# A change to a kernel

A Trainium2 kernel in raw Bass. Each change is traced through the code before it is run; then its result is given, and at the end why.

## The inputs

From the reference program:

~~~python
D_MODEL = 1024
BATCH = 1
SEQ = 1024
DEPTH = 2
GRID_W = 64
CTX_LEN = 256
Q_BLOCK = 128
ROPE_BASE = 10000.0
RMS_EPS = 1e-6
LN_EPS = 1e-5
MLA_HEADS = 8
MLA_Q_LORA = 384
MLA_KV_LORA = 256
MLA_NOPE = 64
MLA_ROPE = 32
MLA_V = 64
MLA_QK = MLA_NOPE + MLA_ROPE
MLA_SCALE = MLA_QK ** -0.5
HEAD_DIM = 64
GQA_HEADS = 8
GQA_KV_HEADS = 2
GQA_GROUP = GQA_HEADS // GQA_KV_HEADS
GQA_SCALE = HEAD_DIM ** -0.5
MIX_WIDTH = MLA_HEADS * MLA_V + GQA_HEADS * HEAD_DIM
IN_SPLITS = (MLA_Q_LORA,
             MLA_Q_LORA + MLA_KV_LORA,
             MLA_Q_LORA + MLA_KV_LORA + MLA_ROPE,
             MLA_Q_LORA + MLA_KV_LORA + MLA_ROPE + GQA_HEADS * HEAD_DIM,
             MLA_Q_LORA + MLA_KV_LORA + MLA_ROPE + (GQA_HEADS + GQA_KV_HEADS) * HEAD_DIM)
IN_COLS = MLA_Q_LORA + MLA_KV_LORA + MLA_ROPE + (GQA_HEADS + 2 * GQA_KV_HEADS) * HEAD_DIM
N_GROUPS = 4
EXPERTS_PER_GROUP = 8
N_EXPERTS = N_GROUPS * EXPERTS_PER_GROUP
TOP_K = 2
D_FF_EXPERT = 512
MOE_BLOCK = 128
def setup_inputs(seed: int = 0) -> dict:
    key = jax.random.key(seed)
    ks = jax.random.split(key, 26)
    f32 = jnp.float32
    L, D = DEPTH, D_MODEL
    def nrm(k, shape, scale):
        return jax.random.normal(k, shape, f32) * scale
    return {
        "x": nrm(ks[0], (BATCH, SEQ, D), 1.0),
        "c": nrm(ks[1], (BATCH, D), 1.0),
        "ctx": nrm(ks[2], (BATCH, CTX_LEN, D), 1.0),
        "c_ctx": nrm(ks[3], (D,), 1.0),
        "w_ada": nrm(ks[4], (L, D, 6 * D), D ** -0.5),
        "b_ada": nrm(ks[5], (L, 6 * D), 0.02),
        "w_in": nrm(ks[6], (L, D, IN_COLS), D ** -0.5),
        "g_q_a": 1.0 + nrm(ks[7], (L, MLA_Q_LORA), 0.02),
        "w_q_b": nrm(ks[8], (L, MLA_Q_LORA, MLA_HEADS * MLA_QK), MLA_Q_LORA ** -0.5),
        "g_kv_a": 1.0 + nrm(ks[9], (L, MLA_KV_LORA), 0.02),
        "w_kv_b": nrm(ks[10], (L, MLA_KV_LORA, MLA_HEADS * (MLA_NOPE + MLA_V)), MLA_KV_LORA ** -0.5),
        "g_gqa_q": 1.0 + nrm(ks[11], (L, HEAD_DIM), 0.02),
        "g_gqa_k": 1.0 + nrm(ks[12], (L, HEAD_DIM), 0.02),
        "w_o": nrm(ks[13], (L, MIX_WIDTH, D), MIX_WIDTH ** -0.5 * BETA),
        "ln1_g": 1.0 + nrm(ks[14], (L, D), 0.02),
        "ln1_b": nrm(ks[15], (L, D), 0.02),
        "w_router_grp": nrm(ks[16], (L, D, N_GROUPS), D ** -0.5),
        "b_router_grp": nrm(ks[17], (L, N_GROUPS), 0.01),
        "w_router_exp": nrm(ks[18], (L, D, N_EXPERTS), D ** -0.5),
        "b_router_exp": nrm(ks[19], (L, N_EXPERTS), 0.01),
        "w_gate": nrm(ks[20], (L, N_EXPERTS, D, D_FF_EXPERT), D ** -0.5),
        "w_up": nrm(ks[21], (L, N_EXPERTS, D, D_FF_EXPERT), D ** -0.5),
        "w_down": nrm(ks[22], (L, N_EXPERTS, D_FF_EXPERT, D), D_FF_EXPERT ** -0.5 * BETA),
        "ln2_g": 1.0 + nrm(ks[23], (L, D), 0.02),
        "ln2_b": nrm(ks[24], (L, D), 0.02),
    }
def setup_inputs(seed=0):
    import zlib
    import numpy as np
    out = dict(_drawn_inputs(seed))
    spreads = {}
    factors = {'ctx': 4.284,
     'g_q_a': 8.0,
     'g_kv_a': 8.0,
     'g_gqa_q': 8.0,
     'g_gqa_k': 8.0,
     'b_router_grp': 8.0,
     'b_router_exp': 6.266}
    for name, (base, spread) in spreads.items():
        noise = np.random.default_rng([zlib.crc32(name.encode()), seed]).standard_normal(out[name].shape)
        drawn = base * np.exp(spread * noise) if base else spread * noise
        out[name] = __import__('jax').numpy.asarray(drawn.astype(out[name].dtype))
    for name, factor in factors.items():
        out[name] = (out[name] * factor).astype(out[name].dtype)
    return out
~~~

## The kernel

This version passes the check below. Parts that the changes do not touch are left out, as marked.

~~~python
import numpy as np
import concourse.bass as bass
from concourse import mybir
from contextlib import ExitStack, contextmanager
F32 = mybir.dt.float32
I32 = mybir.dt.int32
F32R = mybir.dt.float32r
ALU = mybir.AluOpType
ACT = mybir.ActivationFunctionType
AX = mybir.AxisListType
P = 128
D = 1024
# ... lines 13 to 15 left out
KC = D // P
# ... lines 17 to 31 left out
G_ALL = H_GQA + H_KV
Z_V = Z_G + G_ALL * HD
Z_ALL = Z_V + H_KV * HD
NGRP, PER, NE, TOPK, FF = 4, 8, 32, 2, 512
# ... lines 36 to 39 left out
AD_N, AD_Q, AD_K, AD_BUF = 1024, 256, 2, 4
# ... lines 41 to 46 left out
        self.eng, self.sem, self.base, self.n = eng, sem, 0, 0
# ... lines 48 to 66 left out
def projections(nc, A, S, C, R, layer):
# ... lines 68 to 70 left out
    with ExitStack() as cx:
        new_semaphore = cx.enter_context(semaphores(nc))
        def sb(name, shape, dt=F32):
            return cx.enter_context(nc.sbuf_tensor(f"{name}{layer}", shape, dt))
        def sem(name, start=1):
            return new_semaphore(f"{name}{layer}", start)
# ... lines 77 to 84 left out
        hT = sb("hT", [P, KC, P])
# ... lines 86 to 89 left out
        rstd = sb("rstd", [P, 2 + G_ALL])
# ... lines 91 to 108 left out
        tp = [cx.enter_context(nc.psum_tensor(f"tp{b}_{layer}", [P, 4, P], F32)) for b in range(2)]
# ... lines 110 to 121 left out
        else:
# ... lines 123 to 134 left out
            gate_loaded, late_gate = sem("gate_loaded", 0), sem("late_gate", 0)
            y_first, y_used, c_step, mv_ready = sem("y_first"), sem("y_used"), sem("c_step"), sem("mv_ready")
            c_rstd, c_centered, x_ready, x_stored = sem("c_rstd"), sem("c_centered"), sem("x_ready"), sem("x_stored")
            c_veps, c_used = sem("c_veps"), sem("c_used")
        w_loaded, x_loaded, z_loaded = sem("w_loaded"), sem("x_loaded"), [sem(f"z_loaded{n}", 0) for n in range(3)]
        prep = sem("prep", 0)
        t_full, freed, hi_done = sem("t_full"), [sem("freed0"), sem("freed1")], sem("hi_done")
# ... lines 142 to 147 left out
        block = cx.enter_context(nc.Block())
# ... lines 149 to 157 left out
        def _(sp):
# ... lines 159 to 221 left out
        def _(pool):
            def gather(t):
                pool.dma_start(cy[:, :, :], S["y_s"].rearrange("(t p k) n -> t p k n", p=P, k=TOPK)[t]).then_inc(y_loaded, 16)
            def spread(t):
                pool.wait_ge(mv_ready, t + 2)
                nc.gpsimd.tensor_tensor(cveps[:, :], cmv[:, 1:2], C["eps"][:, 15:16], ALU.add).then_inc(c_veps, 1)
                pool.wait_ge(c_veps, t + 2)
                nc.gpsimd.tensor_tensor(crstd[:, :], cveps[:, :], C["mhalf"][:, 0:1], ALU.pow).then_inc(c_rstd, 1)
            if not first_layer:
                gather(0)
            if first_layer:
# ... lines 233 to 237 left out
                bias = A["b_ada"].rearrange("l n -> (l n)").rearrange("(i j n) -> j i n", j=4, n=AD_Q)
# ... lines 239 to 253 left out
            def norm(t):
                pool.wait_ge(norm_in, t + 2)
                pool.wait_ge(act_step, 2 * t + 3)
                nc.gpsimd.tensor_tensor(ms[:, :], ms[:, :], C["eps"][:, 0:2 + G_ALL], ALU.add).then_inc(eps_added, 1)
                pool.wait_ge(eps_added, t + 2)
                nc.gpsimd.tensor_tensor(rstd[:, :], ms[:, :], C["mhalf"][:, 0:2 + G_ALL], ALU.pow).then_inc(norm_out, 1)
# ... lines 260 to 286 left out
        def _(act):
            def part_a1(t, g):
                act.wait_ge(t_full, g + 2)
                act.wait_ge(z_full, 3 * t + 1)
                for k in range(4):
                    ins = nc.scalar.activation(hT[:, k, :], tp[0][:, k, :], ACT.Identity,
                                               bias=modt[:, bass.ds(t, 1), 0, k:k + 1].rearrange("p a b -> p (a b)"),
                                               scale=modt[:, bass.ds(t, 1), 1, k:k + 1].rearrange("p a b -> p (a b)"))
# ... lines 295 to 307 left out
            def first_y(t):
                act.wait_ge(y_loaded, 16 * (t + 1))
                act.wait_ge(y_used, t + 1)
                nc.scalar.activation(cv[:, :], cy[:, 0, :], ACT.Copy,
                                     scale=R["wt"][:, 0, bass.ds(t, 1)]).then_inc(y_first, 1)
# ... lines 313 to 320 left out
            def part_a2(t):
# ... lines 322 to 329 left out
                nc.scalar.activation(qa[:, 0:3, :].rearrange("p a n -> p (a n)"), z[:, 0:QLORA], ACT.Copy,
                                     scale=rstd[:, 0:1])
                nc.scalar.activation(qa[:, 3:5, :].rearrange("p a n -> p (a n)"), z[:, QLORA:Z_KR], ACT.Copy,
                                     scale=rstd[:, 1:2]).then_inc(qa_ready, 1)
# ... lines 334 to 429 left out
        def _(dve):
# ... lines 431 to 537 left out
            def ad_take(step):
# ... lines 539 to 541 left out
                row = ad_row[:, bass.ds(step, 1), :].rearrange("p a n -> p (a n)")
# ... lines 543 to 612 left out
        def _(pe):
# ... lines 614 to 721 left out
def attention(nc, S, C, layer):
    G0 = H_MLA // 2
    first_layer = layer < DEPTH - 1
    U = []
# ... lines 726 to 728 left out
        for half in range(2):
            U.append((pair, CT + half * LT // 2, LT // 2, NT))
    LATENT = [u for u in range(len(U)) if U[u][3] == NT]
# ... lines 732 to 734 left out
    def place(u):
# ... lines 736 to 753 left out
    begun = [(v, s) for v in early for s in range(2 * U[v][2])] + [(LATENT[1], s) for s in range(2)]
# ... lines 755 to 778 left out
    with ExitStack() as cx:
        new_semaphore = cx.enter_context(semaphores(nc))
        def sb(n, shape, dt=F32):
            return cx.enter_context(nc.sbuf_tensor(f"at_{n}{layer}", shape, dt))
        def sem(n):
            return new_semaphore(f"at_{n}{layer}", 0)
# ... lines 785 to 802 left out
        k_loaded, g_loaded, v_loaded = [[sem(f"k_loaded{s}{x}") for x in range(2)] for s in range(2)], [sem(f"g_loaded{x}") for x in range(2)], sem("v_loaded")
# ... lines 804 to 808 left out
        r_full, den_taken, inv_done, ot_ready, o_stored = sem("r_full"), sem("den_taken"), sem("inv_done"), sem("ot_ready"), [sem(f"o_stored{s}") for s in range(2)]
        block = cx.enter_context(nc.Block())
# ... lines 811 to 830 left out
        def _(sp):
# ... lines 832 to 877 left out
        def _(pe):
# ... lines 879 to 981 left out
        def _(act):
# ... lines 983 to 1012 left out
            nc.scalar.activation(kl[HD:HD + 1, :, :].rearrange("p h n -> p (h n)"),
                                 ones[HD:HD + 1, :].to_broadcast([1, H_KV * NT * P]), ACT.Copy).then_inc(ones_set, 1)
# ... lines 1015 to 1027 left out
        def _(dve):
# ... lines 1029 to 1032 left out
            def accumulate(u, k):
# ... lines 1034 to 1037 left out
                if k == 1:
                    if u >= 2:
                        dve.wait_ge(r_full, u - 1)
# ... lines 1041 to 1061 left out
            dve.wait_ge(r_full, u + 1)
# ... lines 1063 to 1071 left out
        def _(pool):
            pool.wait_ge(k_loaded[0][1], 16)
            pool.wait_ge(q_loaded[2][1], 16)
            pool.dma_start(va[:, :, :], S["v_s"].rearrange("(t p) n -> p t n", p=P)).then_inc(v_loaded, 16)
            pool.dma_start(kg[:, :, :].bitcast(F32), S["k_gqa"][:, 0:H_KV, :]).then_inc(g_loaded[0], 16)
            pool.dma_start(kl[0:HD, :, :].bitcast(F32), S["k_gqa"][0:HD, H_KV:2 * H_KV, :]).then_inc(g_loaded[1], 16)
            for u in range(len(U) - 1):
                nq, s = U[u][2] * P, u % 2
                n = 2 * nq // RC
                pool.wait_ge(den_taken, u + 1)
                for h in range(2):
                    pool.dma_start(S["den_s"][s:s + 1, h * nq:(h + 1) * nq], den[VD * h:VD * h + 1, s, 0:nq]).then_inc(den_kept, 16)
                pool.wait_ge(den_kept, 32 * (u + 1))
                pool.dma_start(dc[0:n, s, :], S["den_s"][s, 0:2 * nq].rearrange("(p b) -> p b", b=RC)).then_inc(dc_loaded, 16)
                pool.wait_ge(inv_done, u + 1)
                pool.dma_start(S["inv_s"][s, 0:2 * nq].rearrange("(p b) -> p b", b=RC), rc[0:n, s, :]).then_inc(r_kept, 16)
                pool.wait_ge(r_kept, 16 * (u + 1))
                if u >= 2:
                    pool.wait_ge(ot_ready, u - 1)
                for h in range(2):
                    pool.dma_start(rinv[VD * h:VD * h + VD, s, 0:nq], S["inv_s"][s, h * nq:(h + 1) * nq].partition_broadcast(VD)).then_inc(r_spread, 16)
                pool.wait_ge(r_spread, 32 * (u + 1))
                if u >= 2:
                    pool.wait_ge(o_stored[s], 16 * (u // 2))
                nc.gpsimd.tensor_tensor(ot[:, s, 0:U[u][2], :].rearrange("p a n -> p (a n)"), raw[:, s, 0:nq],
                                        rinv[:, s, 0:nq], ALU.mult).then_inc(ot_ready, 1)
def norm_steps(nc, dve, ch, u, stats, mv, rs_wait, gain, bias, out, filler):
# ... lines 1099 to 1102 left out
    rstd = rs_wait(nc.vector.bn_aggr(mv[:, :], stats[:, :, :]))
    ch.link(nc.vector.tensor_scalar(u[:, :], u[:, :], mv[:, 0:1], rstd, ALU.subtract, ALU.mult))
    ch.link(nc.vector.tensor_tensor(u[:, :], u[:, :], gain, ALU.mult))
    return nc.vector.tensor_tensor(out, u[:, :], bias, ALU.add)
def pool_rstd(nc, pool, C, mv, veps, rstd, mv_ready, eps_done, rstd_ready, t):
    pool.wait_ge(mv_ready, t + 2)
# ... lines 1109 to 1115 stand in the diff
    streams = (0, 1) if n_ctx else (1,)
    NR = NGRP + NE
    WP = 4
    PK = KC // WP
    name = f"{layer}"
    with ExitStack() as cx:
        new_semaphore = cx.enter_context(semaphores(nc))
        def sb(n, shape, dt=F32):
            return cx.enter_context(nc.sbuf_tensor(f"mr_{n}_{name}", shape, dt))
        def sem(n):
            return new_semaphore(f"mr_{n}_{name}", 0)
# ... lines 1127 to 1131 left out
        bc = sb("bc", [P, 2, 3, D])
        ln = sb("ln", [P, 2, D])
# ... lines 1134 to 1139 left out
        x1 = sb("x1", [P, D])
        hs = sb("hs", [P, D])
        h = sb("h", [P, D])
        hT = sb("hT", [P, KC, P])
        stats = sb("stats", [P, 2, 6])
# ... lines 1145 to 1163 stand in the diff
            return ap.rearrange("(t p) n -> t p n", p=P)[t + first]
        @block.sync
        def _(sp):
            def load(t):
                sp.dma_start(ot[:, t % 2], S["o_s"][t + first]).then_inc(o_loaded[t % 2], 16)
            load(0)
            for p in range(WP):
# ... lines 1171 to 1176 stand in the diff
        @block.gpsimd
        def _(pool):
            def rows(part, n, done):
                c0 = layer * 6 * D + part * D
                for stream in streams:
                    pool.dma_start(bc[:, stream, n, :], S["ada"][stream, c0:c0 + D].partition_broadcast(P)).then_inc(done, 16)
            rows(2, 0, gate_loaded)
            pool.dma_start(ln[:, 0, :], A["ln1_g"][layer].partition_broadcast(P)).then_inc(v_loaded, 16)
            pool.dma_start(ln[:, 1, :], A["ln1_b"][layer].partition_broadcast(P)).then_inc(v_loaded, 16)
            rows(4, 2, v_loaded)
            rows(3, 1, v_loaded)
            pool.dma_start(w_r[:, :, 0:NGRP], A["w_router_grp"][layer].rearrange("(p a) n -> p a n", a=KC)).then_inc(v_loaded, 16)
            pool.dma_start(w_r[:, :, NGRP:NR], A["w_router_exp"][layer].rearrange("(p a) n -> p a n", a=KC)).then_inc(v_loaded, 16)
            pool.dma_start(b_r[:, 0:NGRP], A["b_router_grp"][layer].partition_broadcast(P)).then_inc(v_loaded, 16)
            pool.dma_start(b_r[:, NGRP:NR], A["b_router_exp"][layer].partition_broadcast(P)).then_inc(v_loaded, 16)
            for t in range(n_tiles):
                pool.wait_ge(mv_ready, t + 1)
# ... lines 1194 to 1201 stand in the diff
                act.wait_ge(o_loaded[t % 2], 16 * (t // 2 + 1))
                if t >= 2:
                    act.wait_ge(mix_full, 2 * (t - 1))
# ... lines 1205 to 1211 stand in the diff
                else:
                    src = row(S["x_s"], t)
                act.dma_start(xt[:, :], src).then_inc(x_loaded, 16)
            load_x(0)
            take_o(0)
            for p in range(WP):
                part = slice(p * PK, (p + 1) * PK)
                act.wait_ge(w_loaded[p], 16)
                nc.scalar.activation(wh[:, part, :], w_o[:, part, :], ACT.Copy).then_inc(wh_done, 1)
            take_o(1)
            for t in range(n_tiles):
                if t > 0:
# ... lines 1224 to 1238 stand in the diff
        @block.tensor
        def _(pe):
            def product(t, n, k):
                out, cols = mps[t % 2][:, n * 512:(n + 1) * 512], slice(n * 512, (n + 1) * 512)
# ... lines 1243 to 1245 left out
            def half(t, n):
                for k in range(KC):
                    ins = product(t, n, k)
                ins.then_inc(mix_full, 1)
            def turn(t):
# ... lines 1251 to 1263 stand in the diff
                    ins = nc.tensor.matmul(rp[:, 0:NR], hT[:, k, :], w_r[:, k, :], start=(k == 0), stop=(k == KC - 1))
                ins.then_inc(r_full, 1)
# ... lines 1266 to 1273 left out
            for t in range(1, n_tiles):
# ... lines 1275 to 1279 left out
                half(t, 0)
                if t == 2:
                    pe.wait_ge(v_loaded, 16 * V_LOADS)
                if t >= 2:
                    route(t - 2)
                half(t, 1)
            for t in range(n_tiles - 2, n_tiles):
                turn(t)
                route(t)
        @block.vector
        def _(dve):
# ... lines 1291 to 1299 stand in the diff
            def norm(t):
                stream = 0 if t < n_ctx else 1
                for n in range(2):
                    dve.wait_ge(mix_full, 2 * t + n + 1)
                    nc.vector.tensor_tensor(u[:, n * 512:(n + 1) * 512], mps[t % 2][:, n * 512:(n + 1) * 512],
                                            bc[:, stream, 0, n * 512:(n + 1) * 512], ALU.mult).then_inc(gated, 1)
                dve.wait_ge(gated, 2 * t + 2)
                dve.wait_ge(x_loaded, 16 * (t + 1))
# ... lines 1308 to 1311 left out
                dve.wait_ge(stats_done, 2 * t + 2)
                nc.vector.memset(filler[:, :], 0.0)
# ... lines 1314 to 1353 stand in the diff
    MAXB = nt
    with ExitStack() as cx:
        new_semaphore = cx.enter_context(semaphores(nc))
        def sb(n, shape, dt=F32):
# ... lines 1358 to 1364 stand in the diff
        m2 = sb("m2", [P, nt])
        q = sb("q", [P, nt])
# ... lines 1367 to 1376 left out
        before = sb("before", [P, nt + 1, NE])
# ... lines 1378 to 1392 left out
        nobody = sb("nobody", [P, nj])
        ids = cx.enter_context(nc.psum_tensor(f"rt_ids{layer}", [P, 512], F32))
# ... lines 1395 to 1407 stand in the diff
            nc.scalar.activation(ex[:, :, :], ex[:, :, :], ACT.Exp).then_inc(exps, 1)
            act.wait_ge(shifted, 3)
            nc.scalar.activation(e2[:, :], e2[:, :], ACT.Exp).then_inc(exps, 1)
        @block.tensor
        def _(pe):
            pe.wait_ge(cnt_ready, 2)
            nc.tensor.matmul(pp[:, 0:(nt + 1) * NE], C["ones"][:, :], before[:, :, :].rearrange("p t e -> p (t e)"), start=True, stop=False)
            nc.tensor.matmul(pp[:, 0:nt * NE], C["tri"][:, :], cnt[:, :, :].rearrange("p t e -> p (t e)"), start=False, stop=True).then_inc(prefix_done, 1)
            pe.wait_ge(slots_ready, 2)
            for k in range(TOPK):
                for t in range(nt):
                    ins = nc.tensor.matmul(ids[:, 0:nj], at_slot[:, k, t, :], in_step[:, k, t, :],
                                           start=(k == 0 and t == 0), stop=(k == TOPK - 1 and t == nt - 1))
            ins.then_inc(ids_done, 1)
        @block.vector
        def _(dve):
# ... lines 1424 to 1427 left out
            def first_equal(out, x, mx, rev, n):
                rr = r[:, :, 0:n]
                ch.link(V.tensor_tensor(rr, x, wide(mx, n), ALU.is_equal))
                ch.link(V.tensor_tensor(rr, rr, rev.unsqueeze(1).to_broadcast([P, nt, n]), ALU.mult))
                ch.link(V.tensor_reduce(q[:, :], rr, AX.X, ALU.max))
# ... lines 1433 to 1439 stand in the diff
            ch.link(V.tensor_tensor(sel[:, :, :, :], le, ohg[:, :, :].unsqueeze(3).to_broadcast([P, nt, NGRP, PER]), ALU.mult))
            ch.link(V.tensor_reduce(leg[:, :, :], sel[:, :, :, :].rearrange("p t g x -> p t x g"), AX.X, ALU.add))
            ch.link(V.tensor_reduce(m1[:, :], leg[:, :, :], AX.X, ALU.max))
            first_equal(oh[0][:, :, :], leg[:, :, :], m1[:, :], T["rev"][:, :], PER)
            ch.link(V.scalar_tensor_tensor(leg[:, :, :], oh[0][:, :, :], -BIG, leg[:, :, :], ALU.mult, ALU.add))
            ch.link(V.tensor_reduce(m2[:, :], leg[:, :, :], AX.X, ALU.max))
            V.tensor_tensor(e2[:, :], m2[:, :], m1[:, :], ALU.subtract).then_inc(shifted, 1)
            first_equal(oh[1][:, :, :], leg[:, :, :], m2[:, :], T["rev"][:, :], PER)
# ... lines 1448 to 1462 left out
            ch.link(V.tensor_tensor(R["wt"][:, 0, 0:nt], m[:, :], pstar[:, :], ALU.mult))
            ch.link(V.tensor_tensor(R["wt"][:, 1, 0:nt], R["wt"][:, 0, 0:nt], e2[:, :], ALU.mult))
# ... lines 1465 to 1471 left out
            ch.link(V.tensor_tensor(b3, nbk[:, :].unsqueeze(1).to_broadcast([P, NE, NE]), T["upto"][:, :, :], ALU.mult))
# ... lines 1473 to 1485 left out
            ch.link(V.tensor_tensor(again[:, :], T["step_no"][:, 0:nj], filled.to_broadcast([P, nj]), ALU.is_lt))
            b2 = again[:, :].rearrange("p (j s) -> p s j", s=2)[:, 0, :]
            ch.link(V.tensor_reduce(steps_half[:, :], b2, AX.X, ALU.add))
            ch.link(V.scalar_tensor_tensor(first[:, :], T["odd"][:, 0:nj], steps_half[:, 0:1], T["half"][:, 0:nj], ALU.mult, ALU.add))
            ch.link(V.tensor_tensor(again[:, :], T["step_no"][:, 0:nj], filled.to_broadcast([P, nj]), ALU.is_ge))
# ... lines 1491 to 1495 left out
            V.tensor_tensor(in_step[:, :, :, :], in_step[:, :, :, :],
                            T["row"][:, :, t0:NT].unsqueeze(3).to_broadcast([P, TOPK, nt, nj]), ALU.mult).then_inc(slots_ready, 1)
# ... lines 1498 to 1510 left out
            dve.wait_ge(ids_done, 2)
# ... lines 1512 to 1514 left out
def experts(nc, A, S, C, R, layer):
# ... lines 1516 to 1521 left out
    with ExitStack() as cx:
        new_semaphore = cx.enter_context(semaphores(nc))
        def sb(n, shape, dt=F32):
            return cx.enter_context(nc.sbuf_tensor(f"ex_{n}{layer}", shape, dt))
        def sem(n, start=1):
            return new_semaphore(f"ex_{n}{layer}", start)
# ... lines 1528 to 1539 left out
        tx = [cx.enter_context(nc.psum_tensor(f"ex_tx{b}_{layer}", [P, 4, P], F32)) for b in range(2)]
# ... lines 1541 to 1545 left out
        x_loaded = [sem(f"x_loaded{u}", 0) for u in range(2)]
# ... lines 1547 to 1552 left out
        block = cx.enter_context(nc.Block(no_gpsimd_drain=True))
# ... lines 1554 to 1556 left out
        def _(pool):
# ... lines 1558 to 1585 left out
        def _(sp):
            n = filled(sp)
            for b in range(nb):
                u = b % 2
                with sp.If(b < n):
                    for p in range(PIECES):
                        sp.wait_ge(raw_full[u][p], 16 * (b // 2 + 2))
                    sp.wait_ge(x_loaded[u], 16 * (b // 2 + 2))
                    sp.wait_ge(y_stored[u], 16 * (b // 2 + 1))
                    sp.sem_inc(y_left, 1)
        @block.tensor
        def _(pe):
# ... lines 1598 to 1659 left out
        def _(act):
            def take_x(b, k):
                act.wait_ge(x_turned, 2 * b + k + 2)
                nc.scalar.activation(xh[:, 4 * k:4 * k + 4, :], tx[k][:, :, :], ACT.Copy).then_inc(xh_done, 1)
            def high(u, p, loads, used):
# ... lines 1665 to 1668 left out
                nc.scalar.activation(wh[:, q], wr[:, u, p], ACT.Copy).then_inc(hi_done, 1)
            def take_h(b, k):
                act.wait_ge(h_turned, 2 * b + k + 2)
                nc.scalar.activation(hh[:, 2 * k:2 * k + 2, :], th[k][:, 0:2, :], ACT.Copy).then_inc(hh_done, 1)
            def out(b, u, m):
                act.wait_ge(y_full, 2 * b + m + 2)
                nc.scalar.activation(y[:, u, m * 512:(m + 1) * 512], yp[:, m * 512:(m + 1) * 512], ACT.Copy).then_inc(y_out, 1)
# ... lines 1676 to 1704 left out
        def _(dve):
            def rest_x(b, k):
                dve.wait_ge(xh_done, 2 * b + k + 2)
                nc.vector.tensor_tensor(xl[:, 4 * k:4 * k + 4, :], tx[k][:, :, :], xh[:, 4 * k:4 * k + 4, :].bitcast(F32),
                                        ALU.subtract).then_inc(xl_done, 1)
            def rest_h(b, k):
                dve.wait_ge(hh_done, 2 * b + k + 2)
                nc.vector.tensor_tensor(hl[:, 2 * k:2 * k + 2, :], th[k][:, 0:2, :], hh[:, 2 * k:2 * k + 2, :].bitcast(F32),
                                        ALU.subtract).then_inc(hl_done, 1)
            def low(b, u, p):
                q = (2 * u + p) % 4
                dve.wait_ge(hi_done, PIECES * b + p + 2)
                nc.vector.tensor_tensor(wl[:, q], wr[:, u, p], wh[:, q].bitcast(F32), ALU.subtract).then_inc(lo_done, 1)
# ... lines 1718 to 1741 left out
def combine(nc, A, S, C, R, layer, out):
    t0 = CT
    nt = NT - t0
    with ExitStack() as cx:
        new_semaphore = cx.enter_context(semaphores(nc))
        def sb(n, shape):
            return cx.enter_context(nc.sbuf_tensor(f"cb_{n}{layer}", shape, F32))
        def sem(n):
            return new_semaphore(f"cb_{n}{layer}", 0)
        y = sb("y", [P, nt, TOPK, D])
        x = sb("x", [P, nt, D])
        bc = sb("bc", [P, 3, D])
# ... lines 1754 to 1756 left out
        x2 = sb("x2", [P, 2, D])
        stats = sb("stats", [P, 2, 2, 6])
# ... lines 1759 to 1771 stand in the diff
            def spread(t):
                pool.wait_ge(mv_ready, t + 1)
# ... lines 1774 to 1792 stand in the diff
            for t in range(nt):
                sp.dma_start(y[:, t], ys[t + t0]).then_inc(y_loaded[t], 16)
            for t in range(nt):
                sp.wait_ge(x2_ready, t + 1)
                sp.dma_start(out[0].rearrange("(t p) n -> t p n", p=P)[t], x2[:, t % 2, :]).then_inc(out_stored[t % 2], 16)
            for b in range(2):
                sp.wait_ge(out_stored[b], 16 * (nt // 2))
        @block.scalar
        def _(act):
            def first_row(t):
                act.wait_ge(y_loaded[t], 16)
# ... lines 1804 to 1815 stand in the diff
            act.dma_start(bc[:, 0, :], S["ada"][1, c0:c0 + D].partition_broadcast(P)).then_inc(gate_loaded, 16)
            act.dma_start(bc[:, 1, :], A["ln2_g"][layer].partition_broadcast(P)).then_inc(norm_loaded, 16)
# ... lines 1818 to 1836 stand in the diff
                dve.wait_ge(gated, t + 1)
                dve.wait_ge(x_loaded[t], 16)
                nc.vector.scalar_tensor_tensor(w, x[:, t, :], ALPHA, w, ALU.mult, ALU.add).then_inc(added, 1)
                dve.wait_ge(added, t + 1)
                for n in range(2):
                    nc.vector.bn_stats(stats[:, t % 2, n, :], u[:, t % 2, n * 512:(n + 1) * 512]).then_inc(stats_done, 1)
# ... lines 1843 to 1856 stand in the diff
    def dram(name, shape):
        S[name] = nc.dram_tensor(name, shape, F32, kind="Internal").ap()
    dram("x_s", [NT * P, D])
    dram("h_s", [NT * P, D])
    dram("o_s", [NT, P, KC, P])
    dram("ada", [2, DEPTH * 6 * D])
    dram("q_mla", [NT, 2, QK, H_MLA, P])
    dram("q_gqa", [NT, P, H_GQA, P])
    dram("k_mla", [2, QK, H_MLA, NT * P])
    dram("k_gqa", [P, 2 * H_KV, NT * P])
    dram("v_s", [NT * P, (H_MLA + H_KV) * VD])
    dram("y_s", [NT * P * TOPK, D])
    dram("den_s", [2, 2 * 512])
    dram("inv_s", [2, 2 * 512])
    with ExitStack() as cx:
        C = {k: cx.enter_context(nc.sbuf_tensor(f"c_{k}", list(consts[k].shape), F32)) for k in CONSTS}
        C["dram"] = consts
        R = {"lg": cx.enter_context(nc.sbuf_tensor("logits", [P, NT, NGRP + NE], F32)),
             "wt": cx.enter_context(nc.sbuf_tensor("weights", [P, TOPK, NT], F32)),
             "src": cx.enter_context(nc.sbuf_tensor("row_from", [P, NJ], I32)),
             "dst": cx.enter_context(nc.sbuf_tensor("row_to", [P, NJ], I32)),
# ... lines 1878 to 1883 stand in the diff
                for k in CONSTS:
                    n = len(consts[k].shape)
                    at = (slice(None),) * n
                    sp.dma_start(C[k][at], consts[k]).then_inc(loaded, 16)
                sp.wait_ge(loaded, 16 * len(CONSTS))
        for layer in range(DEPTH):
            projections(nc, A, S, C, R, layer)
            if stop == "proj":
                return S
# ... lines 1893 to 1902 stand in the diff
        combine(nc, A, S, C, R, DEPTH - 1, out)
    return S
# ... lines 1905 to 1907 left out
def constants():
# ... lines 1909 to 1914 left out
    def all_rows(v):
        return np.ascontiguousarray(np.broadcast_to(np.asarray(v, f), (P,) + np.shape(v)))
    c["rev"] = all_rows(np.arange(PER, 0, -1))
    c["edges"] = all_rows(P * np.arange(NT))
    step = np.arange(NJ)
    c["step_no"] = all_rows(P * step)
    c["odd"] = all_rows(P * (step % 2))
    c["half"] = all_rows(P * (step // 2))
    c["place"] = (2 * i[:, None] + np.arange(2)).astype(f)
    c["slot"] = all_rows(i)
    tok = P * np.arange(NT) + i[:, None]
    c["row"] = (TOPK * tok[:, None, :] + np.arange(TOPK)[:, None] + 1).astype(f)
    e = np.arange(NE)
    c["upto"] = all_rows(e[:, None] >= e[None, :])
    pos = np.arange(SEQ)
    rc = np.stack([pos // GRID_W, pos % GRID_W]).astype(f)
    for name, dim in (("rope_mla", ROPE), ("rope_gqa", HD)):
        half = dim // 2
# ... lines 1933 to 1943 left out
def kernel(**inputs):
# ... lines 1945 to 1947 left out
    arrays, A, consts = {}, {}, {}
    for name in _INS:
        a = np.ascontiguousarray(inputs[name])
        arrays[f"in_{name}"] = a
        A[name] = nc.dram_tensor(f"in_{name}", a.shape, mybir.dt.from_np(a.dtype), kind="ExternalInput").ap()
    for name, a in constants().items():
        arrays[f"const_{name}"] = a
        consts[name] = nc.dram_tensor(f"const_{name}", a.shape, F32, kind="ExternalInput").ap()
# ... lines 1956 to 1959 left out
~~~

## The check

Each version is built for the chip and then run in the instruction-level simulator with its race detector on. The run must end, and the outputs must be finite and agree with the reference within bounds. A version can fail by a data race, a semaphore race, a deadlock, NaN or inf, wrong values, a read of memory that it has not written, or a refusal by the build. The simulator fills memory that was never written with NaN and refuses most reads of bytes that still belong to an earlier tile. The race detector takes semaphore waits and drains, with what follows from them, as order. Queue order serves between TensorE's matmuls and transposes, except in the row-tile case below; on another engine it does not order a compute instruction's write after an earlier compute instruction's read, whatever the distance. It also counts as data races, when nothing orders them, two engines on one PSUM bank and 32-partition quadrant, reads included; two matmuls from different row tiles of one tiling mode into one bank and quadrant; and two Pool instructions in which different Q7 cores both read or both write the same 16 partitions, the cores being counted from each operand's start partition. A wait on an engine's compute instruction covers its earlier compute instructions. Most reads of SBUF or PSUM bytes last written under another tensor's name are refused, padding included.

## Change 1, to the kernel above

~~~diff
--- before.py
+++ after.py
@@ -1109,7 +1109,7 @@
     nc.gpsimd.tensor_tensor(veps[:, :], mv[:, 1:2], C["eps"][:, 15:16], ALU.add).then_inc(eps_done, 1)
     pool.wait_ge(eps_done, t + 2)
     nc.gpsimd.tensor_tensor(rstd[:, :], veps[:, :], C["mhalf"][:, 0:1], ALU.pow).then_inc(rstd_ready, 1)
-def mix_and_route(nc, A, S, C, LG, layer):
+def mix_and_route(nc, A, S, C, T, LG, layer):
     first = 0 if layer < DEPTH - 1 else CT
     n_tiles = NT - first
     n_ctx = CT - first
@@ -1145,19 +1145,18 @@
         mv = sb("mv", [P, 2])
         veps = sb("veps", [P, 1])
         rstd = sb("rstd", [P, 1])
-        shift = sb("shift", [P, 1])
         filler = sb("filler", [P, 1])
         tp = [cx.enter_context(nc.psum_tensor(f"mr_tp{b}_{name}", [P, 4, P], F32)) for b in range(2)]
         mps = [cx.enter_context(nc.psum_tensor(f"mr_mp{b}_{name}", [P, D], F32)) for b in range(2)]
         rp = cx.enter_context(nc.psum_tensor(f"mr_rp_{name}", [P, 512], F32))
         w_loaded, o_loaded = [sem(f"w_loaded{p}") for p in range(WP)], [sem(f"o_loaded{b}") for b in range(2)]
         wh_done, wl_done, oh_done, ol_done = sem("wh_done"), sem("wl_done"), sem("oh_done"), sem("ol_done")
-        gate_loaded, v_loaded, x_loaded, scaled = sem("gate_loaded"), sem("v_loaded"), sem("x_loaded"), sem("scaled")
+        gate_loaded, v_loaded, x_loaded = sem("gate_loaded"), sem("v_loaded"), sem("x_loaded")
         mix_full, gated, added, stats_done = sem("mix_full"), sem("gated"), sem("added"), sem("stats_done")
-        mv_ready, eps_done, rstd_done, shift_ready = sem("mv_ready"), sem("eps_done"), sem("rstd_done"), sem("shift_ready")
-        normed, gained, x1_ready, h_scaled, h_ready = sem("normed"), sem("gained"), sem("x1_ready"), sem("h_scaled"), sem("h_ready")
+        mv_ready, eps_done, rstd_done, centered = sem("mv_ready"), sem("eps_done"), sem("rstd_done"), sem("centered")
+        folded, x1_ready, h_ready = sem("folded"), sem("x1_ready"), sem("h_ready")
         x1_stored, h_stored = sem("x1_stored"), sem("h_stored")
-        t_full, t_act, t_dve, r_full, r_taken = sem("t_full"), sem("t_act"), sem("t_dve"), sem("r_full"), sem("r_taken")
+        t_full, t_taken, r_full, r_taken = sem("t_full"), sem("t_taken"), sem("r_full"), sem("r_taken")
         V_LOADS = 2 * len(streams) + 6
         block = cx.enter_context(nc.Block())
         def row(ap, t):
@@ -1171,6 +1170,8 @@
                 part = slice(p * PK, (p + 1) * PK)
                 sp.dma_start(w_o[:, part, :], A["w_o"][layer].rearrange("(a p) n -> p a n", p=P)[:, part, :]).then_inc(w_loaded[p], 16)
             load(1)
+            for k, tile in T["tiles"].items():
+                sp.dma_start(tile[(slice(None),) * len(tile.shape)], C["dram"][k]).then_inc(T["loaded"], 16)
             for t in range(2, n_tiles):
                 sp.wait_ge(ol_done, t - 1)
                 load(t)
@@ -1194,8 +1195,6 @@
                 nc.gpsimd.tensor_tensor(veps[:, :], mv[:, 1:2], C["eps"][:, 15:16], ALU.add).then_inc(eps_done, 1)
                 pool.wait_ge(eps_done, t + 1)
                 nc.gpsimd.tensor_tensor(rstd[:, :], veps[:, :], C["mhalf"][:, 0:1], ALU.pow).then_inc(rstd_done, 1)
-                pool.wait_ge(rstd_done, t + 1)
-                nc.gpsimd.tensor_scalar(shift[:, :], mv[:, 0:1], rstd[:, 0:1], -1.0, ALU.mult, ALU.mult).then_inc(shift_ready, 1)
         @block.scalar
         def _(act):
             def take_o(t):
@@ -1205,7 +1204,11 @@
                 nc.scalar.activation(oh[:, t % 2], ot[:, t % 2], ACT.Copy).then_inc(oh_done, 1)
             def take_h(t):
                 act.wait_ge(t_full, 2 * t + 1)
-                nc.scalar.activation(hT[:, 0:4, :], tp[0][:, :, :], ACT.Copy).then_inc(t_act, 1)
+                if t > 0:
+                    act.wait_ge(r_full, t)
+                nc.scalar.activation(hT[:, 0:4, :], tp[0][:, :, :], ACT.Copy).then_inc(t_taken, 1)
+                act.wait_ge(t_full, 2 * t + 2)
+                nc.scalar.activation(hT[:, 4:8, :], tp[1][:, :, :], ACT.Copy).then_inc(t_taken, 1)
             def load_x(t):
                 if layer == 0:
                     src = A["ctx"][0].rearrange("(t p) n -> t p n", p=P)[t] if t < n_ctx else A["x"][0].rearrange("(t p) n -> t p n", p=P)[t - n_ctx]
@@ -1224,15 +1227,13 @@
                     take_h(t - 1)
                 if t + 2 < n_tiles:
                     take_o(t + 2)
-                act.wait_ge(shift_ready, t + 1)
-                nc.scalar.activation(z[:, :], u[:, :], ACT.Identity, bias=shift[:, 0:1], scale=rstd[:, 0:1]).then_inc(normed, 1)
                 if t + 1 < n_tiles:
                     act.wait_ge(added, t + 1)
                     load_x(t + 1)
+                act.wait_ge(h_ready, t + 1)
+                act.dma_start(row(S["h_s"], t), h[:, :]).then_inc(h_stored, 16)
                 act.wait_ge(x1_ready, t + 1)
                 act.dma_start(row(S["x_s"], t), x1[:, :]).then_inc(x1_stored, 16)
-                act.wait_ge(h_ready, t + 1)
-                act.dma_start(row(S["h_s"], t), h[:, :]).then_inc(h_stored, 16)
             take_h(n_tiles - 1)
             act.wait_ge(x1_stored, 16 * n_tiles)
             act.wait_ge(h_stored, 16 * n_tiles)
@@ -1251,13 +1252,12 @@
                 pe.wait_ge(h_ready, t + 1)
                 for b in range(2):
                     if t > 0:
-                        pe.wait_ge(t_act if b == 0 else t_dve, t)
+                        pe.wait_ge(t_taken, 2 * t - 1 + b)
                     for k in range(4):
                         ins = nc.tensor.transpose(tp[b][:, k, :], h[:, bass.ts(4 * b + k, P)], C["ident"][:, :])
                     ins.then_inc(t_full, 1)
             def route(t):
-                pe.wait_ge(t_act, t + 1)
-                pe.wait_ge(t_dve, t + 1)
+                pe.wait_ge(t_taken, 2 * t + 2)
                 if t > 0:
                     pe.wait_ge(r_taken, t)
                 for k in range(KC):
@@ -1291,9 +1291,6 @@
             def rest_o(t):
                 dve.wait_ge(oh_done, t + 1)
                 nc.vector.tensor_tensor(ol[:, t % 2], ot[:, t % 2], oh[:, t % 2].bitcast(F32), ALU.subtract).then_inc(ol_done, 1)
-            def take_h(t):
-                dve.wait_ge(t_full, 2 * t + 2)
-                nc.vector.tensor_copy(hT[:, 4:8, :], tp[1][:, :, :]).then_inc(t_dve, 1)
             def logits(t):
                 dve.wait_ge(r_full, t + 1)
                 nc.vector.tensor_tensor(LG[:, t + first, :], rp[:, 0:NR], b_r[:, :], ALU.add).then_inc(r_taken, 1)
@@ -1314,40 +1311,42 @@
                 nc.vector.bn_aggr(mv[:, :], stats[:, :, :]).then_inc(mv_ready, 1)
                 if t + 2 < n_tiles:
                     rest_o(t + 2)
-                dve.wait_ge(normed, t + 1)
-                if t == 0:
-                    dve.wait_ge(v_loaded, 16 * V_LOADS)
-                    for s in streams:
-                        nc.vector.tensor_scalar(bc[:, s, 2, :], bc[:, s, 2, :], 1.0, None, ALU.add).then_inc(scaled, 1)
-                    dve.wait_ge(scaled, len(streams))
-                else:
-                    dve.wait_ge(x1_stored, 16 * t)
-                nc.vector.tensor_tensor(z[:, :], z[:, :], ln[:, 0, :], ALU.mult).then_inc(gained, 1)
-                dve.wait_ge(gained, t + 1)
-                nc.vector.tensor_tensor(x1[:, :], z[:, :], ln[:, 1, :], ALU.add).then_inc(x1_ready, 1)
-                dve.wait_ge(x1_ready, t + 1)
-                nc.vector.tensor_tensor(hs[:, :], x1[:, :], bc[:, stream, 2, :], ALU.mult).then_inc(h_scaled, 1)
-                dve.wait_ge(h_scaled, t + 1)
+                dve.wait_ge(mv_ready, t + 1)
+                nc.vector.scalar_tensor_tensor(hs[:, :], u[:, :], mv[:, 0:1], bc[:, stream, 2, :], ALU.subtract, ALU.mult).then_inc(centered, 1)
+                nc.vector.scalar_tensor_tensor(z[:, :], u[:, :], mv[:, 0:1], ln[:, 0, :], ALU.subtract, ALU.mult).then_inc(centered, 1)
+                dve.wait_ge(centered, 2 * t + 2)
+                dve.wait_ge(rstd_done, t + 1)
                 if t > 0:
                     dve.wait_ge(h_stored, 16 * t)
-                nc.vector.tensor_tensor(h[:, :].rearrange("p (a q) -> p q a", a=KC), hs[:, :].rearrange("p (q a) -> p q a", a=KC),
-                                        bc[:, stream, 1, :].rearrange("p (q a) -> p q a", a=KC), ALU.add).then_inc(h_ready, 1)
+                    dve.wait_ge(t_full, 2 * t)
+                nc.vector.scalar_tensor_tensor(h[:, :].rearrange("p (a q) -> p q a", a=KC), hs[:, :].rearrange("p (q a) -> p q a", a=KC),
+                                               rstd[:, 0:1], bc[:, stream, 1, :].rearrange("p (q a) -> p q a", a=KC),
+                                               ALU.mult, ALU.add).then_inc(h_ready, 1)
+                if t > 0:
+                    dve.wait_ge(x1_stored, 16 * t)
+                nc.vector.scalar_tensor_tensor(x1[:, :], z[:, :], rstd[:, 0:1], ln[:, 1, :], ALU.mult, ALU.add).then_inc(x1_ready, 1)
+            def fold(n, s):
+                nc.vector.scalar_tensor_tensor(z[:, :], bc[:, s, 2, :], 1.0, ln[:, 1, :], ALU.add, ALU.mult).then_inc(folded, 1)
+                dve.wait_ge(folded, 3 * n + 1)
+                nc.vector.tensor_tensor(bc[:, s, 1, :], bc[:, s, 1, :], z[:, :], ALU.add).then_inc(folded, 1)
+                nc.vector.scalar_tensor_tensor(bc[:, s, 2, :], bc[:, s, 2, :], 1.0, ln[:, 0, :], ALU.add, ALU.mult).then_inc(folded, 1)
+                dve.wait_ge(folded, 3 * n + 3)
             rest_o(0)
             for p in range(WP):
                 dve.wait_ge(wh_done, p + 1)
                 part = slice(p * PK, (p + 1) * PK)
                 nc.vector.tensor_tensor(wl[:, part, :], w_o[:, part, :], wh[:, part, :].bitcast(F32), ALU.subtract).then_inc(wl_done, 1)
             rest_o(1)
+            dve.wait_ge(v_loaded, 16 * V_LOADS)
+            for n, s in enumerate(streams):
+                fold(n, s)
             dve.wait_ge(gate_loaded, 16 * len(streams))
             for t in range(n_tiles):
-                if t > 0:
-                    take_h(t - 1)
                 norm(t)
                 if t > 0:
                     logits(t - 1)
-            take_h(n_tiles - 1)
             logits(n_tiles - 1)
-def routing(nc, S, C, R, layer):
+def routing(nc, S, C, tables, R, layer):
     t0 = 0 if layer < DEPTH - 1 else CT
     nt = NT - t0
     nb = n_blocks(nt)
@@ -1358,7 +1357,7 @@
             return cx.enter_context(nc.sbuf_tensor(f"rt_{n}{layer}", shape, dt))
         def sem(n, start=1):
             return new_semaphore(f"rt_{n}{layer}", start)
-        T = {k: sb(f"t_{k}", list(C["dram"][k].shape)) for k in ("rev", "edges", "upto", "odd", "half", "step_no", "slot", "place", "row")}
+        T = tables["tiles"]
         nj = nb + nb % 2 + 2
         m = sb("m", [P, nt])
         m1 = sb("m1", [P, nt])
@@ -1395,13 +1394,9 @@
         pp = cx.enter_context(nc.psum_tensor(f"rt_pp{layer}", [P, 512], F32))
         step, shifted, exps = sem("step"), sem("shifted"), sem("exps")
         cnt_ready, prefix_done = sem("cnt_ready"), sem("prefix_done")
-        slots_ready, ids_done, tables = sem("slots_ready"), sem("ids_done"), sem("tables")
+        slots_ready, ids_done = sem("slots_ready"), sem("ids_done")
         block = cx.enter_context(nc.Block())
         LG = R["lg"][:, t0:NT, :]
-        @block.sync
-        def _(sp):
-            for k, tile in T.items():
-                sp.dma_start(tile[(slice(None),) * len(tile.shape)], C["dram"][k]).then_inc(tables, 16)
         @block.scalar
         def _(act):
             act.wait_ge(shifted, 2)
@@ -1433,7 +1428,7 @@
                 ch.link(V.tensor_tensor(out, rr, wide(q[:, :], n), ALU.is_equal))
             lg = LG[:, :, 0:NGRP]
             le = LG[:, :, NGRP:NGRP + NE].rearrange("p t (g x) -> p t g x", g=NGRP)
-            dve.wait_ge(tables, 16 * len(T) + 1)
+            dve.wait_ge(tables["loaded"], 16 * len(T) * (layer + 1))
             ch.link(V.tensor_reduce(m[:, :], lg, AX.X, ALU.max))
             V.tensor_tensor(ex[:, :, :], lg, wide(m[:, :], NGRP), ALU.subtract).then_inc(shifted, 1)
             first_equal(ohg[:, :, :], lg, m[:, :], T["rev"][:, PER - NGRP:PER], NGRP)
@@ -1759,13 +1754,12 @@
         mv = sb("mv", [P, 2, 2])
         veps = sb("veps", [P, 1])
         rstd = sb("rstd", [P, 2])
-        shift = sb("shift", [P, 2])
         filler = sb("filler", [P, 1])
         y_loaded, x_loaded = [sem(f"y_loaded{t}") for t in range(nt)], [sem(f"x_loaded{t}") for t in range(nt)]
         gate_loaded, norm_loaded, out_stored = sem("gate_loaded"), sem("norm_loaded"), [sem(f"out_stored{b}") for b in range(2)]
         first_done, summed, gated, added, stats_done = sem("first_done"), sem("summed"), sem("gated"), sem("added"), sem("stats_done")
-        mv_ready, eps_done, rstd_done, shift_ready = sem("mv_ready"), sem("eps_done"), sem("rstd_done"), sem("shift_ready")
-        normed, gained, x2_ready = sem("normed"), sem("gained"), sem("x2_ready")
+        mv_ready, eps_done, rstd_done = sem("mv_ready"), sem("eps_done"), sem("rstd_done")
+        centered, x2_ready = sem("centered"), sem("x2_ready")
         block = cx.enter_context(nc.Block())
         @block.gpsimd
         def _(pool):
@@ -1774,19 +1768,8 @@
                 nc.gpsimd.tensor_tensor(veps[:, :], mv[:, t % 2, 1:2], C["eps"][:, 15:16], ALU.add).then_inc(eps_done, 1)
                 pool.wait_ge(eps_done, t + 1)
                 nc.gpsimd.tensor_tensor(rstd[:, t % 2:t % 2 + 1], veps[:, :], C["mhalf"][:, 0:1], ALU.pow).then_inc(rstd_done, 1)
-                pool.wait_ge(rstd_done, t + 1)
-                nc.gpsimd.tensor_scalar(shift[:, t % 2:t % 2 + 1], mv[:, t % 2, 0:1], rstd[:, t % 2:t % 2 + 1], -1.0,
-                                        ALU.mult, ALU.mult).then_inc(shift_ready, 1)
-            pool.wait_ge(norm_loaded, 32)
-            spread(0)
-            for t in range(nt - 1):
-                pool.wait_ge(normed, t + 1)
-                nc.gpsimd.tensor_tensor(z[:, t % 2, :], z[:, t % 2, :], bc[:, 1, :], ALU.mult).then_inc(gained, 1)
-                spread(t + 1)
-                pool.wait_ge(gained, t + 1)
-                if t >= 2:
-                    pool.wait_ge(out_stored[t % 2], 16 * (t // 2))
-                nc.gpsimd.tensor_tensor(x2[:, t % 2, :], z[:, t % 2, :], bc[:, 2, :], ALU.add).then_inc(x2_ready, 1)
+            for t in range(nt):
+                spread(t)
         @block.sync
         def _(sp):
             ys = S["y_s"].rearrange("(t p k) n -> t p k n", p=P, k=TOPK)
@@ -1804,12 +1787,6 @@
                 if t >= 2:
                     act.wait_ge(summed, t - 1)
                 nc.scalar.activation(v[:, t % 2, :], y[:, t, 0, :], ACT.Copy, scale=R["wt"][:, 0, t:t + 1]).then_inc(first_done, 1)
-            def norm(t):
-                act.wait_ge(shift_ready, t + 1)
-                if t >= 2:
-                    act.wait_ge(x2_ready, t - 1)
-                nc.scalar.activation(z[:, t % 2, :], u[:, t % 2, :], ACT.Identity, bias=shift[:, t % 2:t % 2 + 1],
-                                     scale=rstd[:, t % 2:t % 2 + 1]).then_inc(normed, 1)
             c0 = layer * 6 * D + 5 * D
             xs = S["x_s"].rearrange("(t p) n -> t p n", p=P)
             act.dma_start(x[:, 0, :], xs[t0]).then_inc(x_loaded[0], 16)
@@ -1818,19 +1795,14 @@
             act.dma_start(bc[:, 2, :], A["ln2_b"][layer].partition_broadcast(P)).then_inc(norm_loaded, 16)
             for t in range(1, nt):
                 act.dma_start(x[:, t, :], xs[t0 + t]).then_inc(x_loaded[t], 16)
-            first_row(0)
             for t in range(nt):
-                if t + 1 < nt:
-                    first_row(t + 1)
-                norm(t)
+                first_row(t)
         @block.vector
         def _(dve):
             dve.wait_ge(gate_loaded, 16)
-            for t in range(nt):
+            def stats_of(t):
                 w = u[:, t % 2, :]
                 dve.wait_ge(first_done, t + 1)
-                if t >= 2:
-                    dve.wait_ge(normed, t - 1)
                 nc.vector.scalar_tensor_tensor(w, y[:, t, 1, :], R["wt"][:, 1, t:t + 1], v[:, t % 2, :], ALU.mult, ALU.add).then_inc(summed, 1)
                 dve.wait_ge(summed, t + 1)
                 nc.vector.tensor_tensor(w, w, bc[:, 0, :], ALU.mult).then_inc(gated, 1)
@@ -1843,14 +1815,21 @@
                 dve.wait_ge(stats_done, 2 * t + 2)
                 nc.vector.memset(filler[:, :], 0.0)
                 nc.vector.bn_aggr(mv[:, t % 2, :], stats[:, t % 2, :, :]).then_inc(mv_ready, 1)
-            t = nt - 1
-            dve.wait_ge(normed, t + 1)
+            def norm(t):
+                dve.wait_ge(mv_ready, t + 1)
+                nc.vector.scalar_tensor_tensor(z[:, t % 2, :], u[:, t % 2, :], mv[:, t % 2, 0:1], bc[:, 1, :], ALU.subtract, ALU.mult).then_inc(centered, 1)
+                dve.wait_ge(centered, t + 1)
+                dve.wait_ge(rstd_done, t + 1)
+                if t >= 2:
+                    dve.wait_ge(out_stored[t % 2], 16 * (t // 2))
+                nc.vector.scalar_tensor_tensor(x2[:, t % 2, :], z[:, t % 2, :], rstd[:, t % 2:t % 2 + 1], bc[:, 2, :], ALU.mult, ALU.add).then_inc(x2_ready, 1)
+            stats_of(0)
             dve.wait_ge(norm_loaded, 32)
-            nc.vector.tensor_tensor(z[:, t % 2, :], z[:, t % 2, :], bc[:, 1, :], ALU.mult).then_inc(gained, 1)
-            dve.wait_ge(gained, t + 1)
-            dve.wait_ge(out_stored[t % 2], 16 * (t // 2))
-            dve.wait_ge(x2_ready, t)
-            nc.vector.tensor_tensor(x2[:, t % 2, :], z[:, t % 2, :], bc[:, 2, :], ALU.add).then_inc(x2_ready, 1)
+            for t in range(nt):
+                norm(t)
+                if t + 1 < nt:
+                    stats_of(t + 1)
+TABLES = ("rev", "edges", "upto", "odd", "half", "step_no", "slot", "place", "row")
 CONSTS = ("ident", "tri", "ones", "mhalf", "eps")
 def backbone(nc, A, consts, out, stop=None):
     S = {}
@@ -1878,6 +1857,7 @@
              "wi": cx.enter_context(nc.sbuf_tensor("piece_of", [P, 2, NJ], I32)),
              "blk": cx.enter_context(nc.sbuf_tensor("blocks", [P, NJ + 1], I32))}
         loaded = cx.enter_context(nc.semaphore("consts_loaded"))
+        tables_loaded = cx.enter_context(nc.semaphore("tables_loaded"))
         with nc.Block() as block:
             @block.sync
             def _(sp):
@@ -1893,10 +1873,12 @@
             attention(nc, S, C, layer)
             if stop == "attn":
                 return S
-            mix_and_route(nc, A, S, C, R["lg"], layer)
-            if stop == "mix":
-                return S
-            routing(nc, S, C, R, layer)
+            with ExitStack() as tx:
+                tables = {"loaded": tables_loaded, "tiles": {k: tx.enter_context(nc.sbuf_tensor(f"t_{k}{layer}", list(consts[k].shape), F32)) for k in TABLES}}
+                mix_and_route(nc, A, S, C, tables, R["lg"], layer)
+                if stop == "mix":
+                    return S
+                routing(nc, S, C, tables, R, layer)
             if stop == "route":
                 return S
             experts(nc, A, S, C, R, layer)
~~~

### Trace

1. Diff, in order.
- `mix_and_route` gains `T`. `shift` goes, as do `scaled`, `shift_ready`, `normed`, `gained`, `h_scaled`, `t_act` and `t_dve`. `centered`, `folded` and `t_taken` arrive.
- SP issues nine table DMAs on `T["loaded"]` after `load(1)`.
- Pool loses the shift instruction.
- ACT `take_h` copies both halves of `hT`. The z activation goes, and the h store now precedes the x1 store.
- PE `turn`/`route` wait on `t_taken`.
- DVE loses `take_h`, gains `fold`, and builds `hs`, `z`, `h`, `x1` with `scalar_tensor_tensor`.
- `routing` takes ready tables and loses its sync function and its own table semaphore.
- `combine`: the norm moves to DVE alone, Pool keeps only `spread`, ACT only `first_row`.
- `backbone` allocates `tables_loaded` and, per layer, tiles `t_{k}{layer}` around mix and routing.

2. Algebra. The old form was x1 = (u-m)·r·g + b and h = x1·(1+sc) + sh. `fold` writes z=(sc+1)·b, then `bc[:, s, 1]` = sh+z, then `bc[:, s, 2]` = (sc+1)·g. `norm` gives hs=(u-m)·(1+sc)·g and h=hs·r+sh+(1+sc)b, which is the same value. x1 = (u-m)·g·r+b also matches. `rows(4, 2, ...)` puts scale in slot 2 and `rows(3, 1, ...)` puts shift in slot 1. Only fp32 rounding changes.

3. `fold` ordering. With streams (0,1), n=0 waits `folded` 1 before z is read and before slot 2 is overwritten, then waits 3. n=1 overwrites z only after 3, then waits 4 and 6. Layer 1 has streams (1,): n=0, s=1, waits 1 and 3. Are the inputs present? V_LOADS is 2·streams+6: two ln rows, two per stream, four router loads. `dve.wait_ge(v_loaded, 16 * V_LOADS)` asks for all of them, and Pool issues them with no wait in front. No partial count can satisfy it.

4. DVE reuse in mix `norm`, where queue order does not order a write after a read. t=0: gated 2, `mv_ready` 1, centered 2, rstd_done 1, then h, x1. t=1: the first `u` write follows the wait on centered 2, so both readers of u are finished. Is the z write at t=1 ordered after x1(0) read z? `dve.wait_ge(gated, 2 * t + 2)` waits on DVE instructions issued after x1(0) and covers it. The same wait covers hs against h(0). `bn_aggr` overwrites mv after DVE readers (centered) and after Pool's reader, since rstd_done was waited on. A middle trip t=5 repeats this with gated 12 and centered 12.

5. Pool's `rstd` write at t against DVE's reads in h(t-1), x1(t-1): Pool waits `mv_ready` t+1, incremented by a DVE instruction issued after x1(t-1). `veps` is rewritten after that same wait, and DVE had waited rstd_done t before it. These are ordered through DVE.

6. h and x1. h(t) has a DMA reader and a PE reader: `h_stored, 16 * t` and `t_full, 2 * t` cover both. Transposes of tile t-1 raise t_full to 2t, so the count fits. x1(t) waits `x1_stored, 16 * t`. ACT issues h after `h_ready` t+1, then x1 after `x1_ready` t+1, matching DVE's production order. No cross wait forms, because each store DVE needs was issued in ACT's trip t-1.

7. hT and tp. ACT writes hT(t) after `r_full` t, meaning route(t-1) has read it. PE `turn(t)` rewrites tp[0] after t_taken 2t-1 (first copy of tile t-1) and tp[1] after 2t. At t=1 these are 1 and 2. `route(t)` needs 2t+2: both copies. Each tp is 4·128·4 = 2 KiB, one bank, so ACT on tp[0] beside PE on tp[1] does not collide.

8. Can this cycle? The exact place of the loop's `turn` call is in left-out lines 1275 to 1279. DVE's norm(t) needs turn(t-1). That turn must precede route(t-1), which the printed loop runs in PE trip t+1 between half(t+1,0) and half(t+1,1). half(t+1,0) needs o tile t+1, prepared by ACT and DVE in their trip t-1, and the mps half freed by gated(t-1). ACT trip t starts with take_h(t-1), which needs the same turn and `r_full` t-1, route(t-2) in PE trip t. take_o(t+2) then needs mix_full 2t+2, also PE trip t. `rest_o(t + 2)` in norm(t) follows from that. Tail: turn(n-2), take_h(n-2) in ACT's last trip, route(n-2), then norm(n-1) feeds turn(n-1), and ACT's final take_h frees route(n-1). Every edge points backward.

9. Tables. First writer: SP DMA under `t_rev0` and so on; routing reads the same objects. Layer 0 waits 16·9·1 = 144, all nine DMAs; layer 1 waits 288, all eighteen, on a semaphore starting at zero and shared across layers. Layer 1's DMAs come after layer 0's wait, so no early engine completion fills the count. The mix block may end with DMAs in flight, but the tiles stay allocated through routing. Printed readers in routing are DVE only, behind that wait. The local name `tables` no longer hides the dict, since its semaphore is removed.

10. Space in mix: bc 24 KiB, ln 8, three weight copies 96, ot/oh/ol 24, six [P, D] buffers plus hT 28, router about 1.3: about 181 KiB. The tables add about 6 (upto 4 KiB, slot 0.5, the rest small), with a few KiB of consts and R. That stays well below 208 KiB, though some declarations are left out.

11. `combine`, nt=8. DVE order is stats_of(0), norm(0), stats_of(1), norm(1)... u[t%2] is rewritten at t after centered(t-2) was waited on. z[t%2] at t: its reader x2(t-2) precedes stats_of(t-1), whose `summed` wait covers it. x2 at t=2 waits out_stored[0] 16; at t=7 out_stored[1] 48, tiles 1, 3, 5. Pool's rstd(t) follows mv_ready t+1, later than x2(t-2); veps likewise follows rstd_done t. v[t%2] is guarded by summed t-1. ACT runs ahead only two rows, and DVE's first_done is always reachable. bc slots 1 and 2 are behind `norm_loaded` 32. stats and mv are reused after mv_ready and rstd_done waits.

12. Operand legality. Each new `scalar_tensor_tensor` has two SBUF tensors starting at partition 0 and a [P,1] fp32 scalar or an immediate; the rearranged h form has two free dims with equal [128, 8] shapes. The Trainium skill's page "VectorE: DVE Perf Modes" warns about two SBUF inputs in different start quadrants; here all start in quadrant 0. ACT reading PSUM into SBUF is allowed.

13. Weighing: no fault found. The riskiest new access is DVE overwriting h while PE may still transpose it, closed by `dve.wait_ge(t_full, 2 * t)`; next is the table read, closed by the wait on 144·(layer+1). What remains is the hidden lines and rounding near a router tie. The forecast is a pass.

Verdict before the run: it passes the check (chance of passing: 90 in 100).

### Result

The version failed with a semaphore race.

~~~text
SemaphoreRace: DVE (I-7750) increments semaphore 103:rt_shifted0 from 2 to 3 and is not ordered after Activation (I-7689)'s wait for it >= 2, which can be met by SP (I-7679) (incremented it to 1) and also by this update: on hardware the wait may pass after either.
~~~

## Trying a fix

In `routing`, `shifted` starts at 1 by an SP increment (I-7679). ACT's `act.wait_ge(shifted, 2)` counts that one and DVE's first. DVE's second increment, on the `e2` subtraction, follows DVE's first but nothing orders it after SP's, so the two DVE increments alone could satisfy the wait. Before the change, `tables` also started at 1 and was created last, and DVE's wait for `16 * len(T) + 1` needed that start too, likely ordering DVE after every SP start before it. Change 1 replaced it with `tables["loaded"]`, without a start in this block. The repair must restore that order for `shifted` and equally for `exps`, `cnt_ready`, `prefix_done` and `slots_ready`. `ids_done` is now created last; one DVE wait for its start covers them all, while a wait on `shifted` would cover less.

~~~diff
--- before.py
+++ after.py
@@ -1429,4 +1429,5 @@
             lg = LG[:, :, 0:NGRP]
             le = LG[:, :, NGRP:NGRP + NE].rearrange("p t (g x) -> p t g x", g=NGRP)
+            dve.wait_ge(ids_done, 1)
             dve.wait_ge(tables["loaded"], 16 * len(T) * (layer + 1))
             ch.link(V.tensor_reduce(m[:, :], lg, AX.X, ALU.max))
~~~

SP's start meets `ids_done` 1, and PE's increment to 2 comes only after DVE's `slots_ready`, so the new wait neither cycles nor races. DVE's `shifted` increments then follow all SP starts, and ACT's second `exps` increment inherits this through its wait for 3. No semaphore or byte is added. The risks are that the left-out helper may issue starts in another order than creation, and that a later fault in `combine` or layer 1 was hidden. A pass is likely. Chance of passing: 85 in 100.

The patched version passed the check.

The run confirms that one DVE wait on the start of `ids_done` orders the `shifted` updates; that SP issues starts in creation order was a guess at left-out lines, borne out for `shifted`. The patch adds the order that the check asks for and gives up nothing of the change. By the printed counts ACT could not pass early without it, so it quiets the check rather than mending a fault that a chip would meet. It was not run on a chip. "equally for" claims too much: `slots_ready` has one printed increment, `.then_inc(slots_ready, 1)`, so the wait for 2 needs the start anyway.

## Why change 1 failed

For a wait for at least a count, an increment that the wait did not count is safe when it is ordered after the wait, or after every increment that the wait counted; here one counted increment was the start. The message names that start, SP's I-7679, and finds the increment to 3 not ordered after the wait. Before the change, `dve.wait_ge(tables, 16 * len(T) + 1)` likely gave the order after the start; where SP issues the starts is in left-out lines.

On a chip, as the printed counts go, 2 without the start needs both DVE increments and 3 needs all, so ACT passes late, never early.

The trace in hindsight. Step 9 stopped short. It compared the tables' data counts, 144 and 288, and closed with "The local name `tables` no longer hides the dict, since its semaphore is removed." It never asked what the removed `+ 1` had ordered.

The printed code gave the clues: `sem(n, start=1)`, waits such as `act.wait_ge(shifted, 2)` that count one above the DVE increments, and the old 16·9+1 = 145. Only the message names SP's part, but a start count of 1 had to come from some instruction. The removed wait was the only printed one that made DVE depend on such a start before its first `shifted` update; `dve.wait_ge(ids_done, 2)` counts one too, but later.

Step 1 listed the loss of the sync function and of the table semaphore, and no step followed what else the wait on that semaphore had ordered. Step 13 therefore ranked data hazards, the hidden lines and rounding, and "no fault found" was false. The data orderings of steps 4 to 7 and 11 are not contradicted by the result; the patched version keeps those lines.

To carry over. When a load and its wait move out of a block whose semaphores start above zero, check what else that wait ordered, especially the start increments. Where such a semaphore is incremented more than once and a wait is for at least an earlier count, each later increment is safe when it is ordered after that wait, or after every increment that the wait counted, the start included.
